# A change to a kernel

A Trainium2 kernel in raw Bass. Each change is traced through the code before it is run; then its result is given, and at the end why.

## The inputs

From the reference program:

~~~python
D_MODEL = 1024
BATCH = 1
SEQ = 128
DEPTH = 1
DEC_BATCH = 1
DEC_SEQ = 512
PAST_LEN = 128
GRID_W = 64
POOL_WIDTH = 512
POOL_GROUPS = 4
POOL_GROUP_DIM = POOL_WIDTH // POOL_GROUPS
POOL_WINDOWS = (2, 4, 8, 16)
N_RET_HEADS = 4
RET_DK = 128
RET_DV = 256
RET_QK_WIDTH = N_RET_HEADS * RET_DK
RET_V_WIDTH = N_RET_HEADS * RET_DV
IN_WIDTH = POOL_WIDTH + 2 * RET_QK_WIDTH + 2 * RET_V_WIDTH
RET_CHUNK = 128
N_BRANCHES = 2
N_EXPERTS = 16
EXPERT_FF = 2816
EC_CAPACITY_FACTOR = 2
ROPE_BASE = 10000.0
EPS = 1e-6
kernel_name = "hybrid_pool_retention_ec_moe_diffusion_step"
_drawn_inputs = setup_inputs
def setup_inputs(seed: int = 0) -> dict:
    key = jax.random.key(seed)
    ks = jax.random.split(key, 26)
    f32 = jnp.float32
    nrm = lambda k, shape, s: jax.random.normal(k, shape, f32) * s
    gamma0 = 1.0 - 2.0 ** (-5.0 - np.arange(N_RET_HEADS, dtype=np.float32))
    decay_init = jnp.asarray(np.log(-np.log(gamma0)).astype(np.float32))
    return {
        "x_prompt": nrm(ks[0], (BATCH, SEQ, D_MODEL), 1.0),
        "x_sample": nrm(ks[1], (DEC_BATCH, DEC_SEQ, D_MODEL), 1.0),
        "c": nrm(ks[2], (DEC_BATCH, D_MODEL), 1.0),
        "state_ret": nrm(ks[3], (DEC_BATCH, DEPTH, 2, N_RET_HEADS, RET_DK, RET_DV), 1.0),
        "c_ctx": nrm(ks[4], (D_MODEL,), 1.0),
        "w_ada": nrm(ks[5], (DEPTH, D_MODEL, 6 * D_MODEL), 0.5 * D_MODEL ** -0.5),
        "b_ada": nrm(ks[6], (DEPTH, 6 * D_MODEL), 0.02),
        "norm1_g": 1.0 + nrm(ks[7], (DEPTH, D_MODEL), 0.02),
        "w_in": nrm(ks[8], (DEPTH, D_MODEL, IN_WIDTH), D_MODEL ** -0.5),
        "w_pool": nrm(ks[9], (DEPTH, POOL_GROUPS, POOL_GROUP_DIM, POOL_GROUP_DIM), POOL_GROUP_DIM ** -0.5),
        "pool_scale": 1.0 + nrm(ks[10], (DEPTH, POOL_WIDTH), 0.02),
        "w_pool_out": nrm(ks[11], (DEPTH, POOL_WIDTH, D_MODEL), POOL_WIDTH ** -0.5),
        "ret_decay": decay_init[None, None, :] + nrm(ks[12], (DEPTH, 2, N_RET_HEADS), 0.05),
        "ret_gn_g": 1.0 + nrm(ks[13], (DEPTH, RET_V_WIDTH), 0.02),
        "w_ret_out": nrm(ks[14], (DEPTH, RET_V_WIDTH, D_MODEL), RET_V_WIDTH ** -0.5),
        "w_branch_gate": nrm(ks[15], (DEPTH, D_MODEL, N_BRANCHES * D_MODEL), D_MODEL ** -0.5),
        "b_branch_gate": nrm(ks[16], (DEPTH, N_BRANCHES * D_MODEL), 0.02),
        "w_out": nrm(ks[17], (DEPTH, D_MODEL, D_MODEL), D_MODEL ** -0.5),
        "norm2_g": 1.0 + nrm(ks[18], (DEPTH, D_MODEL), 0.02),
        "w_router": nrm(ks[19], (DEPTH, D_MODEL, N_EXPERTS), D_MODEL ** -0.5),
        "w_exp_gate": nrm(ks[20], (DEPTH, N_EXPERTS, D_MODEL, EXPERT_FF), D_MODEL ** -0.5),
        "w_exp_up": nrm(ks[21], (DEPTH, N_EXPERTS, D_MODEL, EXPERT_FF), D_MODEL ** -0.5),
        "w_exp_down": nrm(ks[22], (DEPTH, N_EXPERTS, EXPERT_FF, D_MODEL), EXPERT_FF ** -0.5),
        "final_norm_g": 1.0 + nrm(ks[23], (D_MODEL,), 0.02),
    }
def setup_inputs(seed=0):
    import zlib
    import numpy as np
    out = dict(_drawn_inputs(seed))
    spreads = {}
    factors = {'pool_scale': 8.0,
     'ret_gn_g': 8.0,
     'b_branch_gate': 8.0,
     'norm2_g': 8.0,
     'final_norm_g': 2.907}
    for name, (base, spread) in spreads.items():
        noise = np.random.default_rng([zlib.crc32(name.encode()), seed]).standard_normal(out[name].shape)
        drawn = base * np.exp(spread * noise) if base else spread * noise
        out[name] = __import__('jax').numpy.asarray(drawn.astype(out[name].dtype))
    for name, factor in factors.items():
        out[name] = (out[name] * factor).astype(out[name].dtype)
    return out
~~~

## The kernel

This version passes the check below. Parts that the changes do not touch are left out, as marked.

~~~python
import numpy as np
import concourse.bass as bass
from concourse import mybir
from contextlib import ExitStack
F32 = mybir.dt.float32
F32R = mybir.dt.float32r
I32 = mybir.dt.int32
U32 = mybir.dt.uint32
ALU = mybir.AluOpType
ACT = mybir.ActivationFunctionType
AX = mybir.AxisListType
P = 128
D = 1024
# ... lines 14 to 16 left out
NT = NS + 1
# ... lines 18 to 23 left out
DV = 256
NE = 16
FF = 2816
C_S, C_P = 2 * L_S // NE, 2 * L_P // NE
CAP = C_S + C_P
GRID_W = 64
EPS = 1e-6
WB = 2048
RAW_T = 3
SPLIT_T = 2
PIECES = 8
# ... lines 35 to 41 stand in the diff
CHUNKS = ((0, 512), (512, 1024), (1024, FH))
EB = 2 * FH
PER = 4
NB = 6 * PER
RAW_E = 2 * PER
SPLIT_E = 3
DOWN_AT, DOWN_N = (0, 3, 6, 9), (3, 3, 3, 2)
TILE_EDGE = (0, 6, 11)
NG = 6
assert EB * PER == FTH * D and EB == 2 * FH
C_ID, C_DPL, C_DMI, C_QF, C_QB, C_KP, C_COS, C_SIN, C_EDGE, C_END = (
    0, 128, 256, 384, 512, 640, 642, 642 + 512, 642 + 1024, 642 + 1024 + 64)
def shape_tables():
    i = np.arange(P, dtype=np.float32)
    t = np.zeros((P, C_END), np.float32)
    t[:, C_ID:C_ID + P] = np.eye(P, dtype=np.float32)
# ... lines 58 to 79 left out
def trunk_blocks():
    ada = [("ada", b) for b in range(8, 24)]
    return ([("a1", i) for i in range(PIECES)] + [("qk", i) for i in range(4)] + [("v", b) for b in range(4)] + ada
            + [("g", b) for b in range(4)] + [("u", 0), ("u", 1)] + [("sr", b) for b in range(4)]
            + [("ro", b) for b in range(4)] + [("sp", b) for b in range(4)] + [("po", 0), ("po", 1)]
# ... lines 85 to 89 left out
def acc_units():
# ... lines 91 to 99 left out
        for lt in range(NT + 1):
# ... lines 101 to 106 left out
    for b in BRANCH:
        if b == ("sp", 0):
            out += [(("pg", g, f), "product") for g in range(4) for f in range(2)]
        if b[0] != "wo":
            engine = "act" if b[0] in ("g", "u", "sr", "sp") else "dve"
# ... lines 112 to 114 left out
def tr_units():
    out = [(("vec", 0, 0), "act"), (("vec", 1, 0), "act")]
# ... lines 117 to 124 left out
    for lt in ORDER:
# ... lines 126 to 131 left out
class Plan:
    def __init__(self, units, banks):
        self.at = {u: i for i, (u, _) in enumerate(units)}
        self.engine = [e for _, e in units]
        self.banks = banks
        self.n = len(units)
    def bank(self, u):
        return self.banks[self.at[u] % len(self.banks)]
# ... lines 140 to 149 left out
ACC = Plan(acc_units(), (0, 1, 2, 3, 4))
LAST_IN = {ACC.banks[i % 5]: i for i in range(ACC.n - 5, ACC.n)}
# ... lines 152 to 155 left out
def build(nc, x_prompt, x_sample, c, state_ret, c_ctx, w_ada, b_ada, norm1_g, w_in, w_pool, pool_scale,
          w_pool_out, ret_decay, ret_gn_g, w_ret_out, w_branch_gate, b_branch_gate, w_out, norm2_g,
          w_router, w_exp_gate, w_exp_up, w_exp_down, final_norm_g, tables, y_prompt, y_sample, new_state):
    ctx = ExitStack()
    with ctx:
        base = 16512
        def at(name, offset, shape, dt=F32):
            return nc.alloc_sbuf_tensor_at(name, shape, dt, offset=base + offset)
        A, X, CC, RT, HT, M0 = 0, 45056, 65536, 116736, 141312, 174080
        act_hi, act_lo = at("act_hi", A, [P, KT, T], F32R), at("act_lo", A + 20480, [P, KT, T], F32R)
        cos_t, sin_t = at("cos_t", A + 40960, [P, NS, DK]), at("sin_t", A + 43008, [P, NS, DK])
        x_in = at("x_in", X, [P, NT, D])
# ... lines 168 to 174 stand in the diff
        qk_in = at("qk_in", X + 4096, [P, NT, H * DK])
        q_rope = at("q_rope", X + 14336, [P, 2, H * DK])
        probs = at("probs", A + 40960, [P, 2, P])
        rope_tmp = at("rope_tmp", X, [P, H * DK])
        q_t, k_t = at("q_t", CC, [P, H, T]), at("k_t", CC + 10240, [P, H, T])
        k_n = at("k_n", CC + 20480, [P, NT, H * DK])
        v_n = at("v_n", CC + 30720, [P, NT, H * DV])
        ret_hi, ret_lo = at("ret_hi", CC, [P, KT, T], F32R), at("ret_lo", CC + 20480, [P, KT, T], F32R)
        pooled = at("pooled", CC + 40960, [P, 4, T])
        py_hi, py_lo = at("py_hi", CC, [P, 4, T], F32R), at("py_lo", CC + 10240, [P, 4, T], F32R)
        sig_p = at("sig_p", CC + 20480, [P, KT, T])
        raw_t = at("raw_t", RT, [P, RAW_T, WB])
        wt_hi, wt_lo = at("wt_hi", HT, [P, SPLIT_T, WB], F32R), at("wt_lo", HT + 16384, [P, SPLIT_T, WB], F32R)
        place = [M0]
        def misc(name, shape, dt=F32, alias=None):
            size = int(np.prod(shape[1:])) * 4
            size += -size % 32
            if alias is not None:
                return at(name, alias, shape, dt)
            place[0] += size
# ... lines 195 to 200 stand in the diff
            (16, 24), (24, 32), (32, 40), (40, 44), (44, 60), (60, 108)))
        scond = misc("scond", [P, 2, KT])
        sc_hl = misc("sc_hl", [P, 4, KT], F32R)
        ada_row_sb = at("ada_row_sb", A + 41984, [4, 2, 256])
        gs1 = misc("gs1", [P, KT, 2])
        lgam = misc("lgam", [P, 2, H])
        kdec = misc("kdec", [P, 2, H])
        cdec = misc("cdec", [P, 2, H])
        kpow = misc("kpow", [P, 2])
        edge = misc("edge", [P, 4, 16])
# ... lines 211 to 237 left out
        raw_e = [at("raw_e0", CC, [P, PER * EB]), at("raw_e1", A, [P, PER * EB])]
        SP0 = CC + 45056
        we_hi = [at(f"we_hi{i}", SP0 + o, [P, EB], F32R) for i, o in enumerate((0, 22528, 45056))]
        we_lo = [at(f"we_lo{i}", o, [P, EB], F32R) for i, o in enumerate((SP0 + 11264, SP0 + 33792, X))]
        wo_hi = [wt_hi[:, 0, :], wt_hi[:, 1, :], at("wo_hi2", CC, [P, WB], F32R)[:], at("wo_hi3", CC + 40960, [P, WB], F32R)[:]]
        wo_lo = [wt_lo[:, 0, :], wt_lo[:, 1, :], at("wo_lo2", CC + 8192, [P, WB], F32R)[:],
                 at("wo_lo3", CC + 24576, [P, WB], F32R)[:]]
        r_tmp = [at("r_tmp0", CC + 49152, [P, 512]), at("r_tmp1", dead + 4096, [P, 512])]
# ... lines 246 to 267 left out
        y_tile = at("y_tile", CC, [P, NT, D])
        y_sq = at("y_sq", CC + 20480, [P, 2, D])
        bank = [ctx.enter_context(nc.psum_tensor(f"bank{i}", [P, 512], F32)) for i in range(8)]
        ada_ps = bank[7]
# ... lines 272 to 274 left out
        def sem(name):
            return ctx.enter_context(nc.semaphore(name))
        s_x = [sem(f"s_x{i}") for i in range(NT)]
        s_cond, s_const, s_decay, s_s0 = sem("s_cond"), sem("s_const"), sem("s_decay"), [sem("s_s0a"), sem("s_s0b")]
        s_pow = sem("s_pow")
        w_landed = [sem(f"w_landed{i}") for i in range(RAW_T)]
        w_hi_done, w_lo_done, ada_done = sem("w_hi_done"), sem("w_lo_done"), sem("ada_done")
        acc_full = sem("acc_full")
        acc_read = {"act": sem("acc_read_act"), "dve": sem("acc_read_dve")}
        tr_full = sem("tr_full")
        tr_read = {"act": sem("tr_read_act"), "dve": sem("tr_read_dve")}
        s_scond, s_ada0, s_ada, s_gs = sem("s_scond"), sem("s_ada0"), sem("s_ada"), sem("s_gs")
        s_x2, s_fg = sem("s_x2done"), sem("s_fg")
        s_ms, s_sqrt, s_rstd, s_xn = sem("s_ms"), sem("s_sqrt"), sem("s_rstd"), sem("s_xn")
# ... lines 289 to 295 stand in the diff
        s_kdec, s_qdec = sem("s_kdec"), sem("s_qdec")
        s_state, s_outst, s_stdma = sem("s_state"), sem("s_outst"), sem("s_stdma")
        s_mv, s_osq, s_on = sem("s_mv"), sem("s_osq"), sem("s_on")
        s_adar, s_adaw, s_bc = sem("s_adar"), sem("s_adaw"), sem("s_bc")
        s_gsil, s_gmul, s_ghi, s_glo = sem("s_gsil"), sem("s_gmul"), sem("s_ghi"), sem("s_glo")
        acc_read["state"], acc_read["product"] = s_state, s_gmul
        s_pool, s_pooled = sem("s_pool"), sem("s_pooled")
        s_x2in = [sem(f"s_x2in{i}") for i in range(NT)]
        s_mixfree = sem("s_mixfree")
        dve_step, act_step = sem("dve_step"), sem("act_step")
        s_sh2, s_lg = sem("s_sh2"), sem("s_lg")
# ... lines 307 to 320 left out
        def w_source(b):
            kind, i = b
            col = {"ada": 0, "u": 0, "v": 1536, "g": 2560, "sr": D, "ro": 0, "sp": 0}
            mat = {"ada": w_ada, "sr": w_branch_gate, "sp": w_branch_gate, "ro": w_ret_out}
# ... lines 325 to 344 left out
            return raw_e[n % RAW_E // PER][:, n % PER * EB:(n % PER + 1) * EB]
        def load_vectors(eng, first, last):
            row = 0
            for i, v in enumerate((c[0], c_ctx, norm1_g[0], norm2_g[0], ret_gn_g[0], pool_scale[0],
                                   b_branch_gate[0], b_ada[0])):
                n = v.shape[0] // P
                if first <= i < last:
                    dst, landed = (cond_rows[row:row + n, :], s_cond) if i < 2 else (vec_rows[row - 16:row - 16 + n, :], s_vec)
                    eng.dma_start(dst, v.rearrange("(k p) -> k p", p=P)).then_inc(landed, 16)
                row += n
# ... lines 355 to 374 stand in the diff
            sp.wait_ge(a1_used, 1)
            load_a1(7)
            load_block(sp, 8)
            for i in range(2):
                sp.wait_ge(a1_lo, 4 + 2 * i)
                load_block(sp, 9 + i)
            for n in range(11, len(BLOCKS)):
                before = n - RAW_T
                if before < WHOLE:
                    sp.wait_ge(wq_lo_done, 2 * (before - PIECES + 1))
                else:
                    sp.wait_ge(w_lo_done, before - WHOLE + 1)
                load_block(sp, n)
            with sp.Fori(0, NE) as e:
                for n in range(NB):
                    if n < RAW_E and n % PER == 0:
                        sp.wait_ge(e_free[n // PER], 1)
                    if n == RAW_E:
                        sp.wait_ge(e_gath, 16)
                    half, i = n // RAW_E, n % PER
                    sp.wait_ge(e_lo, e * NB + n + 1 + (1 if half == 2 and i < PER - 1 else 0))
# ... lines 396 to 406 left out
                    sp.dma_start(dst, src).then_inc(e_landed[n % RAW_E], 16)
            sp.wait_ge(s_acc, 16 * NT + 16 * NE)
            for lt in range(NT):
                sp.dma_start(y_tile[:, lt, :], acc_dram[lt * P:(lt + 1) * P, :]).then_inc(s_fin[lt], 16)
            for lt in range(NT):
                sp.wait_ge(s_y, lt + 1)
                dst = y_sample[0, lt * P:(lt + 1) * P, :] if lt < NS else y_prompt[0]
                sp.dma_start(dst, y_tile[:, lt, :]).then_inc(s_out, 16)
            sp.wait_ge(s_out, 16 * NT)
            sp.wait_ge(s_stdma, 16 * 2 * H)
        @block.gpsimd
        def _(pool):
            for lt in range(NT):
# ... lines 420 to 422 left out
                nc.gpsimd.tensor_scalar(xn[:, lt % 2, :], x_in[:, lt, :], small[:, 24 + lt:25 + lt], None, ALU.mult)\
# ... lines 424 to 426 left out
            for dst, src in (
                (cos_t[:].rearrange("p a b -> p (a b)"), tables[:, C_COS:C_COS + 512]),
                (sin_t[:].rearrange("p a b -> p (a b)"), tables[:, C_SIN:C_SIN + 512]),
                (kpow[:], tables[:, C_KP:C_KP + 2]), (edge[:].rearrange("p a b -> p (a b)"), tables[:, C_EDGE:C_END]),
# ... lines 431 to 438 left out
            pool.wait_ge(acc_full, ACC.full(("k", NT - 1)))
            pool.dma_start(pows[:].rearrange("p a b -> p (a b)"), tables[:, C_DPL:C_DPL + 512]).then_inc(s_pow, 16)
            pool.wait_ge(s_tab, 10)
            def start_states(h):
                if h >= 2:
                    pool.wait_ge(acc_full, ACC.full(("o", h - 2, 4)))
# ... lines 445 to 447 left out
            def decayed_k(h):
                if h == 0:
                    pool.wait_ge(s_rope, 2 * NT)
                else:
                    pool.wait_ge(acc_full, ACC.full(("kvb", h - 1, 4)))
# ... lines 453 to 458 left out
            for h in range(H):
                if h == 0:
                    pool.wait_ge(tr_read["act"], TR_ACT["t", "k", NT - 1])
                else:
                    pool.wait_ge(acc_full, ACC.full(("o", h - 1, 4)))
# ... lines 464 to 577 left out
        def qk_t(kind, lt, tr):
            src = tr(("t", kind, lt))
            dst = (q_t if kind == "q" else k_t)[:, :, lt * P:(lt + 1) * P]
            nc.scalar.activation(dst, src[:, :].rearrange("p (a b) -> p a b", a=H), ACT.Copy).then_inc(tr_read["act"], 1)
        def on_t(h, tr):
            for lt in range(NT):
                src = tr(("on", h, lt))
                nc.scalar.activation(o_t[:, 2 * h:2 * h + 2, lt * P:(lt + 1) * P],
                                     src[:, 0:256].rearrange("p (a b) -> p a b", a=2), ACT.Copy)\
                  .then_inc(tr_read["act"], 1)
        @block.scalar
        def _(act):
            steps = [0]
            def tick(ins):
# ... lines 592 to 599 stand in the diff
                act.wait_ge(*landed(m))
                if m < WHOLE + SPLIT_T:
                    act.wait_ge(qk_used, m - WHOLE + 1)
                else:
                    act.wait_ge(acc_full, LAST_UNIT[BLOCKS[min(m - SPLIT_T, INDEX["po", 1])]])
                dst = wo_hi[m - INDEX["wo", 0]] if m >= INDEX["wo", 0] else wt_hi[:, m % SPLIT_T, :]
                nc.scalar.activation(dst, raw(m), ACT.Copy).then_inc(w_hi_done, 1)
            def acc(u):
                act.wait_ge(acc_full, ACC.full(u))
                return bank[ACC.bank(u)]
            def tr(u):
                act.wait_ge(tr_full, TR.full(u))
                return bank[TR.bank(u)]
# ... lines 613 to 618 left out
                    nc.scalar.activation(qfp[:, h, :], pows[:, 2, :], ACT.Exp, scale=lgam[:, 0, h:h + 1]).then_inc(s_tab, 1)
                    nc.scalar.activation(qbp[:, h, :], pows[:, 3, :], ACT.Exp, scale=lgam[:, 1, h:h + 1]).then_inc(s_tab, 1)
                act.wait_ge(s_lgam, 3)
                nc.scalar.activation(kdec[:], kdec[:], ACT.Exp).then_inc(s_tab, 1)
                nc.scalar.activation(cdec[:], lgam[:], ACT.Exp, scale=float(P)).then_inc(s_tab, 1)
                act.wait_ge(s_marg, 2 * H)
                nc.scalar.activation(mask[:], mask[:], ACT.Exp).then_inc(s_tab, 1)
            act.wait_ge(s_eps, 1)
            nc.scalar.activation(small[:, 47:48], small[:, 46:47], ACT.Silu).then_inc(s_scond, 1)
            nc.scalar.activation(scond[:], tr(("vec", 0, 0))[:, 0:16].rearrange("p (a b) -> p a b", a=2), ACT.Silu)\
# ... lines 629 to 635 stand in the diff
                if lt:
                    act.wait_ge(s_ms, lt)
                nc.scalar.activation(x_sq[:], x_in[:, lt, :], ACT.Square, accum_out=small[:, lt:lt + 1]).then_inc(s_ms, 1)
                act.wait_ge(s_ms, lt + 1)
                nc.scalar.activation(small[:, 16 + lt:17 + lt], small[:, lt:lt + 1], ACT.Sqrt, bias=small[:, 46:47],
                                     scale=1.0 / D).then_inc(s_sqrt, 1)
            def a1_split(i, kk):
                if kk == 0:
                    act.wait_ge(a1_landed[i], 16)
                cs = slice(kk * D, (kk + 1) * D)
                nc.scalar.activation(aw_hi[i - 4][:, cs], a1_raw[i][:, kk, :], ACT.Copy).then_inc(a1_hi, 1)
            def a1_out(c):
                n = 2 if c < 2 else 4
                nc.scalar.activation(a1_row[0:n, c * 512:(c + 1) * 512], acc(("a1", c))[0:n, :], ACT.Copy)\
                  .then_inc(acc_read["act"], 1)
            def qk_split(i, kk):
                if kk == 0:
# ... lines 653 to 655 left out
                    else:
                        act.wait_ge(acc_full, ACC.full(("a1", 3)))
                cs = slice(kk * D, (kk + 1) * D)
                nc.scalar.activation(aw_hi[i][:, cs], raw(8 + i)[:, cs], ACT.Copy).then_inc(wq_hi_done, 1)
            def h_hi(u):
                k, lo, hi, n = H_UNITS[u]
                act.wait_ge(s_htmp, n)
                nc.scalar.activation(act_hi[:, k, lo:hi], xn_t[:, k, lo:hi], ACT.Copy).then_inc(s_hhi, 1)
            def ada_row(b):
                nc.scalar.activation(ada_row_sb[:, b % 2, :], acc(("ada", b, 0))[0:4, 0:256], ACT.Copy)\
                  .then_inc(acc_read["act"], 1)
            def x_out(lt):
# ... lines 668 to 687 stand in the diff
            a1_out(3)
            h_hi(0)
            qk_split(1, 0)
            h_hi(1)
            h_hi(2)
            h_hi(3)
            qk_split(1, 1)
            for i in (2, 3):
                h_hi(2 * i)
                h_hi(2 * i + 1)
# ... lines 698 to 701 left out
            def qk_out(kind, lt):
# ... lines 703 to 705 left out
                nc.scalar.activation(qk_in[:, lt, :], src, ACT.Copy, scale=1.0 if kind == "q" else DK ** -0.5)\
# ... lines 707 to 710 left out
            for lt in range(NT):
                qk_t("q", lt, tr)
# ... lines 713 to 715 left out
            for i in range(4):
# ... lines 717 to 720 left out
                for lt in range(NT):
                    nc.scalar.activation(v_n[:, lt, i * 256:(i + 1) * 256], acc(("v", i, lt))[:, 0:256], ACT.Copy)\
                      .then_inc(acc_read["act"], 1)
                    if i == 0:
                        qk_t("k", lt, tr)
            for h in range(H):
                for lt in range(NT + 1):
                    if lt:
# ... lines 729 to 731 left out
                        nc.scalar.activation(o_raw[:, lt - 1, :], src, ACT.Copy).then_inc(acc_read["act"], 1)
# ... lines 733 to 735 left out
                    if lt == 0 and h:
                        on_t(h - 1, tr)
# ... lines 738 to 741 left out
            for m in range(32, 52):
# ... lines 743 to 745 left out
                if kind == "sp" and i == 0:
                    for z in range(8):
                        act.wait_ge(s_gmul, 16 + z + 1)
                        g, f = z // 2, z % 2
                        nc.scalar.activation(py_hi[:, g, f * HALF:(f + 1) * HALF], rtmp[:, z % 2, :], ACT.Copy)\
                          .then_inc(s_ghi, 1)
                if kind == "g" and i == 1:
                    nc.scalar.activation(adar[:], tr(("ada", 0, 0))[0:96, 0:P], ACT.Copy).then_inc(tr_read["act"], 1)
                    act.wait_ge(tr_read["act"], TR_ACT["ada", 0, 0])
                    nc.scalar.activation(small[:, 60:61], small[:, 24:25], ACT.Copy).then_inc(s_adar, 1)
                    on_t(H - 1, tr)
                split(m + 1)
                for cc in range(4 if kind == "po" else 2):
                    for f in range(2):
                        span = slice(f * HALF, (f + 1) * HALF)
                        if kind == "g":
# ... lines 762 to 767 left out
                            nc.scalar.activation(ret_hi[:, ct, span], rtmp[:, q % 2, :], ACT.Copy).then_inc(s_ghi, 1)
                            q += 1
                        elif kind == "u":
                            ct = 2 * i + cc
                            src = acc((kind, i, cc, f))[:, 0:HALF]
                            nc.scalar.activation(pooled[:, ct, span], src, ACT.Copy).then_inc(acc_read["act"], 1)
                        elif kind in ("sr", "sp"):
# ... lines 775 to 781 left out
                        elif kind == "po":
# ... lines 783 to 785 left out
                            nc.scalar.activation(act_hi[:, ct, span], rtmp[:, z % 2, :], ACT.Copy).then_inc(s_ghi, 1)
            for m in range(52, 56):
                split(m + 1)
            def e_split(e, n):
                act.wait_ge(e_landed[n % RAW_E], 16 * (NB // RAW_E) * e + 16 * (n // RAW_E + 1))
                act.wait_ge(e_used, e * NB + n + 1)
                nc.scalar.activation(we_hi[n % SPLIT_E][:], e_raw(n), ACT.Copy).then_inc(e_hi, 1)
# ... lines 793 to 798 left out
            def h2_to_t(i):
                if i >= 2:
                    act.wait_ge(s_lg, i - 1)
                for j in range(2):
                    src = tr(("h2", ORDER[i], j))
                    nc.scalar.activation(h2_t[:, i % 2, j * 512:(j + 1) * 512], src[:, :], ACT.Copy)\
                      .then_inc(tr_read["act"], 1)
# ... lines 806 to 808 left out
            def aff_to_t(i, n):
                src = tr(("af", i, 0))
                nc.scalar.activation(aff_t[:, 0, i * L_S:i * L_S + n], src[0:NE, 0:n], ACT.Copy).then_inc(tr_read["act"], 1)
# ... lines 812 to 825 left out
            def x_hi(e, i):
                act.wait_ge(e_tr, NG * e + i + 1)
                nc.scalar.activation(xs_hi[:, 4 * i:4 * i + 4, :],
                                     bank[2 + i][:, 0:4 * CAP].rearrange("p (a b) -> p a b", a=4), ACT.Copy).then_inc(e_tr_hi, 1)
            def hid_hi(e, g):
                act.wait_ge(e_tr, NG * e + 2 + g + 1)
                t0, n = FTH * (g // 2) + TILE_EDGE[g % 2], TILE_EDGE[g % 2 + 1] - TILE_EDGE[g % 2]
                nc.scalar.activation(hd_hi[:, t0:t0 + n, :],
                                     bank[HID_BANK[g]][:, 0:n * CAP].rearrange("p (a b) -> p a b", a=n), ACT.Copy)\
# ... lines 835 to 843 left out
            def expert(e, last):
                for n in range(NB):
# ... lines 846 to 853 left out
                    if n in (3, 11):
# ... lines 855 to 857 left out
                        for c, (c0, c1) in enumerate(CHUNKS):
                            nc.scalar.activation(silu_g[:, c0:c1], bank[c][0:CAP, 0:c1 - c0], ACT.Silu).then_inc(e_silu, 1)
# ... lines 860 to 875 left out
        def _(dve):
# ... lines 877 to 888 left out
            def acc(u):
                dve.wait_ge(acc_full, ACC.full(u))
                return bank[ACC.bank(u)]
            def tr(u):
                dve.wait_ge(tr_full, TR.full(u))
                return bank[TR.bank(u)]
            def decay_tables():
                dve.wait_ge(s_exp, 1)
                nc.vector.tensor_scalar(lgam[:], lgam[:], -1.0, None, ALU.mult).then_inc(s_lgam, 1)
                dve.wait_ge(s_lgam, 1)
                dve.wait_ge(s_pow, 16)
                for d in range(2):
                    nc.vector.tensor_scalar(kdec[:, d, :], lgam[:, d, :], kpow[:, d:d + 1], None, ALU.mult).then_inc(s_lgam, 1)
                for h in range(H):
                    nc.vector.tensor_scalar(mask[:, h, :], pows[:, 0, :], lgam[:, 0, h:h + 1], None, ALU.mult).then_inc(s_marg, 1)
                dve.wait_ge(s_marg, H)
                for h in range(H):
# ... lines 906 to 911 stand in the diff
            def inverse(lt):
                dve.wait_ge(s_sqrt, lt + 1)
                nc.vector.reciprocal(small[:, 24 + lt:25 + lt], small[:, 16 + lt:17 + lt]).then_inc(s_rstd, 1)
            def x_out(lt):
                for i in range(2 if lt < 2 else 1):
                    src = tr(("x", lt, i))
                    nc.vector.tensor_copy(xn_t[:, 4 * i:4 * i + 4, lt * P:(lt + 1) * P],
                                          src[:, :].rearrange("p (a b) -> p a b", a=4)).then_inc(tr_read["dve"], 1)
            def a1_split(i, kk):
                dve.wait_ge(a1_hi, 2 * (i - 4) + kk + 1)
                cs = slice(kk * D, (kk + 1) * D)
                nc.vector.tensor_tensor(aw_lo[i - 4][:, cs], a1_raw[i][:, kk, :], aw_hi[i - 4][:, cs].bitcast(F32),
                                        ALU.subtract).then_inc(a1_lo, 1)
# ... lines 925 to 930 left out
                lo, hi = ((0, L_S), (L_S, T))[cnd]
                nc.vector.tensor_scalar(xn_t[:, k, lo:hi], xn_t[:, k, lo:hi], gs1[:, k, cnd:cnd + 1],
                                        ada_t[:, k, cnd:cnd + 1], ALU.mult, ALU.add).then_inc(s_htmp, 1)
            def h_lo(u):
                k, lo, hi, n = H_UNITS[u]
                dve.wait_ge(s_hhi, u + 1)
                nc.vector.tensor_tensor(act_lo[:, k, lo:hi], xn_t[:, k, lo:hi], act_hi[:, k, lo:hi].bitcast(F32),
                                        ALU.subtract).then_inc(s_hlo, 1)
            inverse(0)
            inverse(1)
# ... lines 941 to 955 stand in the diff
            dve.wait_ge(tr_read["act"], 2)
            dve.wait_ge(ada_done, 1)
            nc.vector.tensor_tensor(ada_t[:, 0:8, :], ada_ps[:, A1_SH:A1_SH + 16].rearrange("p (a b) -> p a b", b=2),
                                    bada[:, 0:8].unsqueeze(2).to_broadcast([P, 8, 2]), ALU.add).then_inc(s_ada0, 1)
            qk_split(0, 0)
            dve.wait_ge(ada_done, 2)
            sc = ada_ps[:, A1_SC:A1_SC + 32].rearrange("p (a b) -> p a b", b=4)
            tick(nc.vector.tensor_tensor(ada_t[:, 8:16, :], sc[:, :, 0:2],
                                         bada[:, 8:16].unsqueeze(2).to_broadcast([P, 8, 2]), ALU.add))
            nc.vector.tensor_tensor(ada_t[:, 8:16, :], ada_t[:, 8:16, :], sc[:, :, 2:4], ALU.add).then_inc(s_ada0, 1)
# ... lines 966 to 970 left out
            dve.wait_ge(tr_read["dve"], NT + 2)
            dve.wait_ge(tr_read["act"], TR_ACT["x", NT - 1, 1])
# ... lines 973 to 1058 left out
            for h in range(H):
                for lt in range(NT):
                    src = acc(("sc", h, lt))[:, 0:P]
                    if n_probs >= 2:
                        ph, pl = divmod(n_probs - 2, NT)
                        dve.wait_ge(acc_full, ACC.full(("o", ph, pl)))
# ... lines 1065 to 1090 left out
            for m in range(32, 52):
                kind, i = BLOCKS[m]
                if kind == "sp" and i == 0:
# ... lines 1094 to 1106 left out
                for cc in range(4 if kind == "po" else 2):
                    for f in range(2):
                        span = slice(f * HALF, (f + 1) * HALF)
                        if kind == "g":
                            ct = 2 * i + cc
                            dve.wait_ge(acc_read["act"], ACT_READ_G[z])
                            dve.wait_ge(tr_read["act"], TR_READ_ON[i])
# ... lines 1114 to 1148 left out
            def residual(i):
# ... lines 1150 to 1152 left out
                for c in range(2):
# ... lines 1154 to 1158 left out
                    nc.vector.tensor_tensor(r_tmp[c][:], bank[WO_BANKS[i % 3][c]][:, :], g1_b[:, cnd, cs], ALU.mult)\
# ... lines 1160 to 1178 left out
            def softmax(group, lo, n):
                dve.wait_ge(s_lg, 1 if group == 0 else NT)
                lg = bank[LG_BANK[lo]][:, lo * NE:(lo + n) * NE].rearrange("p (a b) -> p a b", a=n)
# ... lines 1182 to 1189 left out
            def top_k(group, lo, n, cap, c0):
                dve.wait_ge(tr_read["act"], TR_ACT["af", group, 0])
# ... lines 1192 to 1222 left out
            src = tr(("ix", 0, 0))
# ... lines 1224 to 1226 left out
            src = tr(("ga", 0, 0))
            nc.vector.tensor_copy(gate_all[:], src[0:CAP, 0:NE]).then_inc(s_idx, 1)
            dve.wait_ge(s_idx, 2)
            def x_lo(e, i):
                dve.wait_ge(e_tr_hi, NG * e + i + 1)
                nc.vector.tensor_tensor(xs_lo[:, 4 * i:4 * i + 4, :],
                                        bank[2 + i][:, 0:4 * CAP].rearrange("p (a b) -> p a b", a=4),
                                        xs_hi[:, 4 * i:4 * i + 4, :].bitcast(F32), ALU.subtract).then_inc(e_tr_split, 1)
            def hid_lo(e, g):
                dve.wait_ge(e_tr_hi, NG * e + 2 + g + 1)
                t0, n = FTH * (g // 2) + TILE_EDGE[g % 2], TILE_EDGE[g % 2 + 1] - TILE_EDGE[g % 2]
                nc.vector.tensor_tensor(hd_lo[:, t0:t0 + n, :],
                                        bank[HID_BANK[g]][:, 0:n * CAP].rearrange("p (a b) -> p a b", a=n),
# ... lines 1240 to 1249 left out
            def expert(e, last):
# ... lines 1251 to 1253 left out
                for n in range(NB):
                    if n in (7, 15):
# ... lines 1256 to 1258 left out
                        for c, (c0, c1) in enumerate(CHUNKS):
                            dve.wait_ge(e_silu, 6 * e + 3 * half + c + 1)
                            nc.vector.tensor_tensor(hid[:, c0:c1], silu_g[:, c0:c1], bank[3 + c][0:CAP, 0:c1 - c0], ALU.mult)\
# ... lines 1262 to 1271 left out
                    if n == NB - 1:
                        dve.wait_ge(e_used, e * NB + n + 1 + SPLIT_E)
                        dve.wait_ge(s_idx, e + 3)
                        for j in range(2):
                            nc.vector.scalar_tensor_tensor(
                                out=out_rows[:, j * 512:(j + 1) * 512], in0=bank[6 + j][0:CAP, :],
# ... lines 1278 to 1293 left out
        def _(pe):
            mm = nc.tensor.matmul
            def acc(u):
                before = ACC.previous(u)
                if before:
                    pe.wait_ge(acc_read[before[0]], before[1])
                return bank[ACC.bank(u)]
            def tr(u):
                before = TR.previous(u)
                if before:
                    pe.wait_ge(tr_read[before[0]], before[1])
                return bank[TR.bank(u)]
            def transpose(dst, src):
                n = src.shape[0]
                return nc.tensor.transpose(dst, src, ident[0:n, 0:n])
            def ada(b):
# ... lines 1310 to 1314 left out
                for k in range(KT):
                    mm(o[0:4, 0:256], sc_hl[:, :, k], wh[:, k, :], start=k == 0, stop=False, skip_group_check=True)
                    ins = mm(o[0:2, 0:256], sc_hl[:, 0:2, k], wl[:, k, :], start=False, stop=k == KT - 1,
# ... lines 1318 to 1328 left out
            def three(out, pairs, count):
                i = 0
                for a, b in pairs:
                    ins = mm(out, a, b, start=i == 0, stop=i == count - 1)
# ... lines 1333 to 1348 left out
            def by_channels(b, hi, lo, kts, width):
                m = INDEX[b]
                pe.wait_ge(w_lo_done, m - WHOLE + 1)
                wh = wt_hi[:, m % SPLIT_T, :].rearrange("p (k f) -> p k f", k=kts)
                wl = wt_lo[:, m % SPLIT_T, :].rearrange("p (k f) -> p k f", k=kts)
                for cc in range(width // P):
                    cs = slice(cc * P, (cc + 1) * P)
                    for f in range(2):
                        o = acc(b + (cc, f))[:, 0:HALF]
                        fs = slice(f * HALF, (f + 1) * HALF)
# ... lines 1359 to 1368 stand in the diff
                    o = tr(("x", lt, i))
                    for a in range(4):
                        k = 4 * i + a
                        ins = transpose(o[:, a * P:(a + 1) * P], xn[:, lt % 2, k * P:(k + 1) * P])
                    ins.then_inc(tr_full, 1)
            def a1_whole(i):
                pe.wait_ge(a1_landed[i], 16)
                for kk in range(2):
                    k = 2 * i + kk
                    for c in range(2):
                        ins = mm(bank[ACC.bank(("a1", c))][0:2, :], scond[:, :, k], a1_raw[i][:, kk, c * 512:(c + 1) * 512],
# ... lines 1380 to 1384 left out
            def a1_pair(i):
                for kk in range(2):
                    k = 2 * (i - 4) + kk
                    o = [bank[ACC.bank(("a1", 2 + c))] for c in range(2)]
                    w = [slice(kk * D + c * 512, kk * D + (c + 1) * 512) for c in range(2)]
                    pe.wait_ge(a1_hi, k + 1)
                    for c in range(2):
                        mm(o[c][0:4, :], sc_hl[:, :, k], aw_hi[i - 4][:, w[c]], start=k == 0, stop=False, skip_group_check=True)
                    pe.wait_ge(a1_lo, k + 1)
                    for c in range(2):
                        ins = mm(o[c][0:2, :], sc_hl[:, 0:2, k], aw_lo[i - 4][:, w[c]], start=False, stop=k == KT - 1,
                                 skip_group_check=True)
                        if k == KT - 1:
                            ins.then_inc(acc_full, 1)
                if i < 7:
                    ins.then_inc(a1_used, 1)
# ... lines 1401 to 1407 left out
            pe.wait_ge(tr_read["act"], 1)
            a1_whole(0)
            pe.wait_ge(s_vec, 16 * 6)
            transpose(tr(("vec", 1, 0))[:, 0:N_VEC - 16], vec_rows[:]).then_inc(tr_full, 1)
            a1_whole(1)
            x_transpose(0)
            a1_whole(2)
            x_transpose(1)
            x_transpose(2)
            a1_whole(3)
            x_transpose(3)
            pe.wait_ge(s_scond, 3)
# ... lines 1420 to 1429 stand in the diff
            a1_channels(2)
            pe.wait_ge(acc_read["act"], 4)
            a1_channels(3)
            def qk_mm(o, c0, i, kk, z, lt):
                k = 2 * i + kk
                w = (aw_hi, aw_lo, aw_hi)[z][i][:, kk * D + c0:kk * D + c0 + 512]
                a = (act_hi, act_hi, act_lo)[z][:, k, lt * P:(lt + 1) * P]
                first, last = QK_ORDER[c0 > 0][0], QK_ORDER[c0 > 0][-1]
                return mm(o[:, :], a, w, start=i == first and kk == 0 and z == 0, stop=i == last and kk == 1 and z == 2)
            o = [acc(("q", lt)) for lt in range(NT)]
# ... lines 1440 to 1465 left out
            def qk_transpose(kind, lt):
                pe.wait_ge(s_rope, lt + 1 + (NT if kind == "k" else 0))
                o = tr(("t", kind, lt))
# ... lines 1469 to 1488 left out
            def on_transpose(h):
                for lt in range(NT):
                    pe.wait_ge(s_on, NT * h + lt + 1)
                    o = tr(("on", h, lt))
# ... lines 1493 to 1496 left out
            pe.wait_ge(tr_read["act"], TR_ACT["t", "k", NT - 1])
            pe.wait_ge(s_ada0, 2)
            for h in range(H):
                pe.wait_ge(s_kdec, 2 * h + 2)
                for u in [("kvf", h, lt) for lt in (0, 1, 2)] + [("kvb", h, lt) for lt in (3, 2, 1)] + [("kvf", h, 4), ("kvb", h, 4)]:
# ... lines 1502 to 1504 left out
                    mm(o, k, v_n[:, lt, h * DV:(h + 1) * DV], start=True, stop=True).then_inc(acc_full, 1)
                pe.wait_ge(s_qdec, 2 * h + 2)
                pe.wait_ge(s_state, 6 * h + 6)
                for lt in range(NT + 1):
                    if lt < NT:
                        sl = slice(lt * P, (lt + 1) * P)
                        mm(acc(("sc", h, lt))[:, 0:P], k_t[:, h, sl], q_t[:, h, sl], start=True, stop=True).then_inc(acc_full, 1)
                    if lt:
# ... lines 1513 to 1515 left out
                        ins = mm(o, probs[:, (NT * h + t) % 2, :], v_n[:, t, h * DV:(h + 1) * DV], start=True, stop=t == NS)
                        if t < NS:
                            mm(o, qf[:, t, :], s0[:, h % 2, 0, :] if t == 0 else states[:, t - 1, :], start=False, stop=False)
                            ins = mm(o, qb[:, t, :], s0[:, h % 2, 1, :] if t == 3 else states[:, 3 + 2 - t, :],
# ... lines 1520 to 1527 left out
            for m in range(32, 52):
# ... lines 1529 to 1532 left out
                if b == ("sp", 0):
                    pe.wait_ge(s_pooled, 1)
                    pe.wait_ge(s_const, 16 * N_CONST)
                    for g in range(4):
                        for f in range(2):
                            mm(acc(("pg", g, f))[:, 0:HALF], wp_sb[:, g, :], pooled[:, g, f * HALF:(f + 1) * HALF],
# ... lines 1539 to 1543 left out
                if b == ("g", 0):
                    pe.wait_ge(s_ada, 1)
                    transpose(tr(("ada", 0, 0))[0:96, 0:P], ada_t[:].rearrange("p a b -> p (a b)")).then_inc(tr_full, 1)
# ... lines 1547 to 1554 left out
            def wo_mm(i, j, c, kk, z):
# ... lines 1556 to 1559 left out
                return mm(bank[WO_BANKS[i % 3][c]][:, :], a, w, start=k == 0 and z == 0, stop=k == KT - 1 and z == 2)
# ... lines 1561 to 1566 left out
            def h2_transpose(i):
                lt = ORDER[i]
                for j in range(2):
                    pe.wait_ge(s_h2, 2 * i + j + 1)
                    o = tr(("h2", lt, j))
# ... lines 1572 to 1575 left out
            def router(i):
                lt = ORDER[i]
                pe.wait_ge(tr_read["act"], TR_READ_H2[lt])
                for k in range(KT):
                    ins = mm(bank[LG_BANK[lt]][:, lt * NE:(lt + 1) * NE], h2_t[:, i % 2, k * P:(k + 1) * P], wr_sb[:, k, :],
# ... lines 1581 to 1588 left out
            def aff_transpose(group, tiles):
                pe.wait_ge(s_aff, 2 - group)
                o = tr(("af", group, 0))
# ... lines 1592 to 1631 left out
            transpose(tr(("ix", 0, 0))[0:CAP, 0:NE], top_f[:]).then_inc(tr_full, 1)
            transpose(tr(("ga", 0, 0))[0:CAP, 0:NE], top_v[:]).then_inc(tr_full, 1)
            def x_group(e, i):
                pe.wait_ge(e_gath, 16 * e + 16)
                for a in range(4):
                    k = 4 * i + a
                    ins = transpose(bank[2 + i][:, a * CAP:(a + 1) * CAP], x_rows[:, k * P:(k + 1) * P])
                ins.then_inc(e_tr, 1)
            def hid_group(e, g):
# ... lines 1641 to 1646 left out
                for i in range(n):
                    ins = transpose(bank[HID_BANK[g]][:, i * CAP:(i + 1) * CAP], hid[:, (t0 + i) * P:(t0 + i + 1) * P])
# ... lines 1649 to 1652 left out
            def hidden(e, n):
                half, up, i = n // RAW_E, n % RAW_E // PER, n % PER
                wh, wl = (w[n % SPLIT_E][:].rearrange("p (k f) -> p k f", f=FH) for w in (we_hi, we_lo))
                for kk in range(2):
                    k = 2 * i + kk
                    for z, (a, w) in enumerate(((xs_hi, wh), (xs_lo, wh), (xs_hi, wl))):
                        for c, (c0, c1) in enumerate(CHUNKS):
# ... lines 1660 to 1664 left out
                            ins = mm(bank[3 * up + c][0:CAP, 0:c1 - c0], a[:, k, :], w[:, kk, c0:c1],
                                     start=k == 0 and z == 0, stop=k == KT - 1 and z == 2)
                ins.then_inc(e_used, 1)
            def down(e, n):
# ... lines 1669 to 1671 left out
                while lo < hi:
                    t, col = FTH * part + lo // D, lo % D
                    end = min(hi, lo - lo % 512 + 512)
                    o = bank[6 + col // 512][0:CAP, col % 512:col % 512 + end - lo]
# ... lines 1676 to 1678 left out
                    for z, (a, w) in enumerate(((hd_hi, wh), (hd_lo, wh), (hd_hi, wl))):
                        ins = mm(o, a[:, t, :], w[:, s], start=t == 0 and z == 0, stop=t == FT - 1 and z == 2,
# ... lines 1681 to 1705 left out
N_VEC = 108
# ... lines 1707 to 1713 left out
LAST_UNIT = {b: max(ACC.full(u) for u in ACC.at if u[:2] == b and len(u) > 2) for b in BLOCKS[WHOLE:] if b[0] != "wo"}
# ... lines 1715 to 1722 left out
ACT_READ_SP = ACT_READ["sp", 3, 1, 1]
# ... lines 1724 to 1746 left out
~~~

## The check

Each version is built for the chip and then run in the instruction-level simulator with its race detector on. The run must end, and the outputs must be finite and agree with the reference within bounds. A version can fail by a data race, a semaphore race, a deadlock, NaN or inf, wrong values, a read of memory that it has not written, or a refusal by the build. The simulator fills memory that was never written with NaN and refuses most reads of bytes that still belong to an earlier tile.

## Change 1, to the kernel above

~~~diff
--- before.py
+++ after.py
@@ -35,7 +35,7 @@
 WHOLE = 12
 ORDER = (4, 0, 1, 2, 3)
 QK_ORDER = ((0, 1, 2, 3), (2, 3, 0, 1))
-WARM = 16
+WARM = (10, 6)
 FT = FF // P
 FTH = FT // 2
 FH = FF // 2
@@ -168,7 +168,7 @@
         o_t = at("o_t", X, [P, KT, T])
         mix = at("mix", X, [P, KT, T])
         x2 = at("x2", X, [P, NT, D])
-        x_sq = at("x_sq", CC, [P, D])
+        x_sq = at("x_sq", CC + 16384, [P, D])
         xn = at("xn", CC + 22528, [P, 2, D])
         xn_t = at("xn_t", CC + 30720, [P, KT, T])
         a1_row = at("a1_row", CC + 8192, [4, 2 * D])
@@ -195,6 +195,7 @@
             return at(name, place[0] - size, shape, dt)
         ident = misc("ident", [P, P])
         ada_t = misc("ada_t", [P, 48, 2])
+        warm_t = at("warm_t", CC + 1024, [P, P])
         cond_rows, vec_rows = at("cond_rows", CC + 512, [16, P]), at("vec_rows", CC, [N_VEC - 16, P])
         cols = misc("cols", [P, N_VEC])
         n1g, n2g, gng, pscale, bbg, bada = (cols[:, a:b] for a, b in (
@@ -289,7 +290,7 @@
         s_htmp, s_hhi, s_hlo = sem("s_htmp"), sem("s_hhi"), sem("s_hlo")
         a1_landed = [sem(f"a1_landed{i}") for i in range(PIECES)]
         a1_hi, a1_lo, a1_used = sem("a1_hi"), sem("a1_lo"), sem("a1_used")
-        s_vec = sem("s_vec")
+        s_vec, s_warm0 = sem("s_vec"), sem("s_warm0")
         wq_hi_done, wq_lo_done, qk_used = sem("wq_hi_done"), sem("wq_lo_done"), sem("qk_used")
         s_rope = sem("s_rope")
         s_exp, s_lgam, s_marg, s_tab = sem("s_exp"), sem("s_lgam"), sem("s_marg"), sem("s_tab")
@@ -355,20 +356,20 @@
             assert row == N_VEC
         @block.sync
         def _(sp):
+            sp.dma_start(ident[:], tables[:, C_ID:C_ID + P]).then_inc(s_cond, 16)
             def load_a1(i):
                 sp.dma_start(a1_raw[i][:], w_source(("a1", i))[0]).then_inc(a1_landed[i], 16)
             def load_x(lt):
                 sp.dma_start(x_in[:, lt, :], x_dram(lt)).then_inc(s_x[lt], 16)
             load_a1(0)
             load_x(0)
-            load_vectors(sp, 4, 8)
             load_x(1)
             load_a1(1)
             load_x(2)
             load_a1(2)
             load_x(3)
+            load_x(4)
             load_a1(3)
-            load_x(4)
             load_a1(4)
             load_a1(5)
             load_a1(6)
@@ -592,8 +593,7 @@
                 steps[0] += 1
                 ins.then_inc(act_step, 1)
                 act.wait_ge(act_step, steps[0])
-            act.dma_start(ident[:], tables[:, C_ID:C_ID + P]).then_inc(s_cond, 16)
-            load_vectors(act, 0, 4)
+            load_vectors(act, 0, 8)
             def split(m):
                 if m >= len(BLOCKS):
                     return
@@ -629,7 +629,6 @@
               .then_inc(tr_read["act"], 1)
             act.wait_ge(tr_read["act"], 1)
             nc.scalar.activation(sc_hl[:, 0:2, :], scond[:], ACT.Copy).then_inc(s_scond, 1)
-            nc.scalar.activation(cols[:, 16:N_VEC], tr(("vec", 1, 0))[:, 0:N_VEC - 16], ACT.Copy).then_inc(tr_read["act"], 1)
             nc.scalar.activation(small[:, 47:48], small[:, 46:47], ACT.Sqrt).then_inc(s_scond, 1)
             def square(lt):
                 act.wait_ge(s_x[lt], 16)
@@ -668,20 +667,25 @@
                 src = tr(("x", lt, 1))
                 nc.scalar.activation(xn_t[:, 4:8, lt * P:(lt + 1) * P], src[:, :].rearrange("p (a b) -> p a b", a=4), ACT.Copy)\
                   .then_inc(tr_read["act"], 1)
-            for lt in range(NT):
-                square(lt)
+            square(0)
+            square(1)
+            nc.scalar.activation(cols[:, 16:N_VEC], tr(("vec", 1, 0))[:, 0:N_VEC - 16], ACT.Copy).then_inc(tr_read["act"], 1)
+            square(2)
+            square(3)
+            square(4)
             x_out(2)
             a1_split(4, 0)
             a1_split(4, 1)
+            a1_split(5, 0)
+            a1_split(5, 1)
             a1_out(0)
             a1_out(1)
             x_out(3)
-            a1_split(5, 0)
-            a1_split(5, 1)
+            a1_split(6, 0)
+            a1_split(6, 1)
             x_out(4)
-            for i in (6, 7):
-                a1_split(i, 0)
-                a1_split(i, 1)
+            a1_split(7, 0)
+            a1_split(7, 1)
             qk_split(0, 0)
             qk_split(0, 1)
             a1_out(2)
@@ -906,6 +910,7 @@
                     nc.vector.scalar_tensor_tensor(out=mask[:, h, :], in0=pows[:, 1, :], scalar=lgam[:, 1, h:h + 1],
                                                    in1=mask[:, h, :], op0=ALU.mult, op1=ALU.add).then_inc(s_marg, 1)
             nc.vector.memset(small[:, 46:47], EPS).then_inc(s_eps, 1)
+            nc.vector.memset(warm_t[:], 0.0).then_inc(s_warm0, 1)
             dve.wait_ge(tr_read["act"], 1)
             dve.wait_ge(s_scond, 2)
             nc.vector.tensor_tensor(sc_hl[:, 2:4, :], scond[:], sc_hl[:, 0:2, :].bitcast(F32), ALU.subtract).then_inc(s_scond, 1)
@@ -941,15 +946,15 @@
             inverse(2)
             x_out(0)
             inverse(3)
+            inverse(4)
             x_out(1)
-            inverse(4)
             x_out(2)
             a1_split(4, 0)
             a1_split(4, 1)
+            a1_split(5, 0)
             x_out(3)
-            a1_split(5, 0)
+            a1_split(5, 1)
             x_out(4)
-            a1_split(5, 1)
             for i in (6, 7):
                 a1_split(i, 0)
                 a1_split(i, 1)
@@ -1359,10 +1364,14 @@
                         pairs = [pr for k in range(kts) for pr in (
                             (wh[:, k, cs], hi[:, k, fs]), (wh[:, k, cs], lo[:, k, fs]), (wl[:, k, cs], hi[:, k, fs]))]
                         three(o, pairs, 3 * kts).then_inc(acc_full, 1)
+            def warm_up(n):
+                for i in range(n):
+                    mm(bank[ACC.bank(("q", 0))][:, 0:P], warm_t[:], warm_t[:], start=True, stop=True)
+            pe.wait_ge(s_warm0, 1)
+            warm_up(WARM[0])
             pe.wait_ge(s_cond, 16 * 3)
             transpose(tr(("vec", 0, 0))[:, 0:16], cond_rows[:]).then_inc(tr_full, 1)
-            for i in range(WARM):
-                transpose(bank[ACC.bank(("q", 0))][:, 0:P], ident[:])
+            warm_up(WARM[1])
             def x_transpose(lt):
                 pe.wait_ge(s_xn, lt + 1)
                 for i in range(2):
@@ -1420,10 +1429,10 @@
             a1_pair(4)
             x_transpose(4)
             a1_pair(5)
+            a1_pair(6)
             pe.wait_ge(acc_read["act"], 2)
             a1_channels(0)
             a1_channels(1)
-            a1_pair(6)
             a1_pair(7)
             pe.wait_ge(s_ada0, 1)
             pe.wait_ge(acc_read["act"], 3)
~~~

### Trace

1. Hunks in order:
   - `WARM` becomes (10, 6).
   - `x_sq` moves from CC to CC+16384.
   - New `warm_t` at CC+1024, [128,128], and new semaphore `s_warm0`.
   - The sync queue loads `ident` first, drops `load_vectors(sp, 4, 8)`, and issues `load_x(4)` before `load_a1(3)`.
   - The scalar queue issues all eight vector loads.
   - The `cols` copy moves after `square(1)`.
   - On ACT, `a1_split(5)` precedes `a1_out(0)` and `a1_split(6)` precedes `x_out(4)`.
   - DVE gains the `warm_t` memset, runs `inverse(4)` before `x_out(1)`, and puts `a1_split(5,0)` before `x_out(3)` and `(5,1)` before `x_out(4)`.
   - PE warms up with matmuls in the bank of ("q",0), ten before and six after the first transpose. `a1_pair(6)` goes ahead of `a1_channels(0)`.

2. Bytes in CC. `vec_rows` is 0..512 and `cond_rows` 512..1024. `warm_t` is 128*4 = 512 bytes, so 1024..1536. `a1_row` is 2048*4 = 8192 bytes, at 8192..16384. `x_sq` is now 16384..20480, and `xn` starts at 22528. These names are disjoint. The first later names over bytes 0..20480 are `q_t` (0..10240) and `k_t` (10240..20480). Both are written by ACT in `qk_t`, after `tr(("t", kind, lt))`. PE's increment for that transpose comes long after its warm-up and vector reads. `square` waits `s_ms, lt + 1` on ACT itself, so the `x_sq` writes are complete before ACT writes `k_t`. Lines 211 to 237, which place `a1_raw` and `aw_hi`, are left out. Among the printed names nothing collides.

3. Why did `x_sq` move? Squares 0 and 1 now run before the `cols` copy, hence possibly before PE reads `vec_rows`. At the old address a square would have overwritten rows 0..1024 bytes that PE still needs. At CC+16384 it does not.

4. Counts for loads. `s_cond` receives `ident` (sync) plus two cond rows (scalar): 3*16 = 48, matching `pe.wait_ge(s_cond, 16 * 3)`. `s_vec` receives i = 2..7, six loads, 96, matching `16 * 6`. Both waits take the full sum. The Trainium skill's DMA page says that only the full count shows the data landed, and that partial counts shared by two transfers do not. No partial wait is printed, so the move between queues is harmless.

5. Warm-up. The DVE line `memset(warm_t[:], 0.0).then_inc(s_warm0, 1)` is the sole increment, and PE waits 1 before the first matmul. It follows the eps memset, before DVE's first wait on `tr_read`, so no cycle forms through PE. The operands are fp32 in SBUF, [128,128] each. The output is 128 fp32 columns of one bank, legal for a matmul. Each has `start=True, stop=True`. Could the stale zeros enter the q sum? `qk_mm` has `start=` on its first matmul, which by the skill's PSUM page clears the bits over the bank and overwrites. All 16 also precede `a1_whole(0)` on PE, whose writes finish in program order. `ident` is no longer touched by warm-up and is read only after the `s_cond` wait.

6. Does the moved `cols` copy change semaphore meaning? `tr_read["act"]` goes to 1 at `scond` and 2 at `cols`. The squares increment only `s_ms` and `s_sqrt`, and `x_out(2)` is still later. So DVE's `dve.wait_ge(tr_read["act"], 2)` before reading `bada` still means `cols`. PE's vec-1 transpose needs `s_vec` and `a1_whole(0)`, neither of which depends on squares. Squares 0 and 1 need only `s_x` and their own steps.

7. `s_scond`: Silu gives 1, `sc_hl` 2, then the Sqrt dummy and the DVE subtract each add one, reaching 4, while PE waits 3. Could PE proceed without the subtract? Sqrt now comes sooner. Before that wait PE runs `x_transpose(3)`, which waits `s_xn` at 4. That value needs `inverse(3)` on DVE, whose queue the PSUM page calls strict FIFO and which issues the subtract earlier, and it needs `square(3)`, after Sqrt. Both increments therefore precede the wait, which is then already met. DVE's own wait for 2 follows ordered ACT increments.

8. Deadlock through the x path. DVE: `inverse(0..2)`, `x_out(0)`, `inverse(3)`, `inverse(4)`, `x_out(1)`. `inverse(4)` needs `square(4)`, which needs `s_x[4]` and the `cols` copy. None of those needs `x_out(1)`. PE's `x_transpose(2)` may need the bank that `x_out(1)` frees, and that DVE step is reachable. ACT reaches `x_out(2)` only after all squares, which do not wait on it.

9. The a1 chain by count:
   - ACT splits 4 and 5 give `a1_hi` 1..4, needing only landed pieces 4 and 5, whose loads have no printed wait ahead of them. DVE's (5,0) waits 3, already reachable before `x_out(3)`.
   - ACT then waits for `a1` units 0 and 1, finished by `a1_whole(3)`. `x_out(3)` follows, freeing what `x_transpose(4)` needs.
   - PE `a1_pair(5)` waits `a1_lo` 4, from DVE (5,1) after `x_out(3)`.
   - `a1_pair(6)` waits `a1_hi` 6 and `a1_lo` 6. ACT's split 6 comes after `x_out(3)`. DVE's follows `x_out(4)`, whose transposes PE issued before `a1_pair(5)`.
   - Piece 7 loads after `a1_used` 1, from `a1_whole(0)`, so ACT's split 7 is met. Pair 7 waits 8 on both. The trips 4, 6 and 7 all resolve.

10. Does advancing `a1_pair(6)` disturb channels? Pair 6 writes the banks of ("a1",2) and ("a1",3). `ada_ps` is bank 7, and `acc_read["act"] >= 2` still comes from `a1_out(0)` and `a1_out(1)`. The sum order k = 4, 5 for piece 6 follows 2, 3 as before.

11. Does an earlier split lose an order? `a1_split(5)` formerly ran after `a1_out(0)` and `a1_out(1)`, which implied all of `a1_whole`. `a1_split(6)` formerly ran after `x_out(4)`. If `aw_hi[1]` shared bytes with `a1_raw[3]`, or `aw_hi[2]` with `xn`, the write would now be unordered with PE's read. Those addresses are in left-out lines. This stays an open risk, not a finding.

12. `load_x(4)` writes its own tile of `x_in` under `s_x[4]`, and `square(4)` waits for it. Reordering it against `a1_raw[3]` removes no printed wait.

13. Weighing: no printed line gives a certain fault. The riskiest new access is the PE read of `warm_t`, closed by `pe.wait_ge(s_warm0, 1)`; the relocated `x_sq` is closed by the byte ranges in step 2. The remaining doubt is unseen aliasing of `aw_hi`, which would be a data race. The forecast is a pass.

Verdict before the run: it passes the check (chance of passing: 77 in 100).

### Result

The version passed the check. It also gave the right result on a Trainium2 chip.

## Why change 1 passed

A near version failed with a data race:

~~~text
RaceCondition: Single-core race (core 0)
WRITE(x_sq_57) without proper synchronization with prior op WRITE(vec_rows_81) that updates s_vec to 16, but this WRITE only waited on s_vec >= 0. The prior op is SDMA packets on HWDGE queue of Activation (qActDynamicHW) engines 0,1,2,3,4,5,6,7 (#2 on engine 0).
Prior Instruction I-805 : ACT DMACopy out=[dt.float32@vec_rows_81_set:[[128, 8], [1, 128]]] in=[dt.float32@in_norm1_g_dram_set:[[128, 8], [1, 128]]] queue=qActDynamicHW mode=Copy oob_is_err=True cce_op=AluOpType.bypass single_packet=False ant_dge_precooked=True  update:S[s_vec]+=16
[cut]
~~~

From that version to this one:

~~~diff
--- before.py
+++ after.py
@@ -169,5 +169,5 @@
         mix = at("mix", X, [P, KT, T])
         x2 = at("x2", X, [P, NT, D])
-        x_sq = at("x_sq", CC, [P, D])
+        x_sq = at("x_sq", CC + 16384, [P, D])
         xn = at("xn", CC + 22528, [P, 2, D])
         xn_t = at("xn_t", CC + 30720, [P, KT, T])
@@ -196,4 +196,5 @@
         ident = misc("ident", [P, P])
         ada_t = misc("ada_t", [P, 48, 2])
+        warm_t = at("warm_t", CC + 1024, [P, P])
         cond_rows, vec_rows = at("cond_rows", CC + 512, [16, P]), at("vec_rows", CC, [N_VEC - 16, P])
         cols = misc("cols", [P, N_VEC])
@@ -910,5 +911,5 @@
                                                    in1=mask[:, h, :], op0=ALU.mult, op1=ALU.add).then_inc(s_marg, 1)
             nc.vector.memset(small[:, 46:47], EPS).then_inc(s_eps, 1)
-            nc.vector.memset(xn[:, 0, 0:P], 0.0).then_inc(s_warm0, 1)
+            nc.vector.memset(warm_t[:], 0.0).then_inc(s_warm0, 1)
             dve.wait_ge(tr_read["act"], 1)
             dve.wait_ge(s_scond, 2)
@@ -1366,5 +1367,5 @@
             def warm_up(n):
                 for i in range(n):
-                    mm(bank[ACC.bank(("q", 0))][:, 0:P], xn[:, 0, 0:P], xn[:, 0, 0:P], start=True, stop=True)
+                    mm(bank[ACC.bank(("q", 0))][:, 0:P], warm_t[:], warm_t[:], start=True, stop=True)
             pe.wait_ge(s_warm0, 1)
             warm_up(WARM[0])
~~~

The weak spot is the `cols` copy moving behind `square(1)`. Before the change, ACT ran that copy ahead of every `square`. It waits in `tr(("vec", 1, 0))` for a transpose that PE issues only after `pe.wait_ge(s_vec, 16 * 6)`, so all six `vec_rows` loads had landed before `x_sq`, then at `CC`, was written over them. After the move, `square(0)` and `square(1)` carry no wait that implies `s_vec`.

`x_sq = at("x_sq", CC + 16384, [P, D])` keeps this right: `x_sq` spans bytes 16384 to 20480 per partition of CC, while `vec_rows` spans 0 to 512. `warm_t` at 1024 to 1536 and `a1_row` at 8192 to 16384 are also clear of both.

The near version kept the early squares and `x_sq` at `CC`. Its message names the pair: the `x_sq` write had waited only on `s_vec >= 0`, against I-805, the ACT-queue load of `in_norm1_g_dram` into `vec_rows`. The rule, from the code and message, is that a DMA load on the scalar queue and an engine's later write to the same bytes need an ordering wait, or, as with these fp32 buffers, disjoint bytes.

The other differing lines swap `xn[:, 0, 0:P]` for `warm_t`; the message shows nothing about them, and a fault there is not run.

The trace in hindsight. Step 3 decided it: the moved copy lets early squares meet `vec_rows`, and the new address separates them. One detail there is false: "rows 0..1024 bytes that PE still needs". Of those bytes PE then still needed only 0..512, since ACT had already waited for the transpose of `cond_rows`. Step 3 also missed that `x_sq` at the old address would have covered `warm_t` at 1024..1536, which the six warm-up matmuls issued after that transpose still read. The message's pair is the load's write, not PE's read.

Step 7 rested partly on left-out Pool lines for what raises `s_xn`. Step 11 left open the aliasing of `aw_hi` under earlier splits; the run reported no race there, though the addresses are not printed.

To carry over. When a copy that waits for a load is moved behind writes to a buffer aliasing the loaded rows, list the writes that its wait had protected and compare their byte ranges with those rows.
